# A change to a kernel

A Trainium2 kernel in raw Bass. Each change is traced through the code before it is run; then its result is given, and at the end why.

## The inputs

From the reference program:

~~~python
D_MODEL = 1024
BATCH = 1
SEQ = 512
DEPTH = 2
DEC_BATCH = 8
DEC_SEQ = 8
PAST_LEN = 1024
PAGE_SIZE = 128
HEAD_DIM = 64
GLA_HEADS = D_MODEL // 256
GLA_DV = 64
GLA_DK = 32
GLA_RANK = 16
GLA_TAU = 16.0
HGRN_HEADS = D_MODEL // 256
HGRN_DK = 64
HGRN_DV = 64
ATT_HEADS = D_MODEL // 128
DILATED_GROUPS = ((128, 1), (512, 4), (2048, 16))
WINDOW_MAX = 2048
ROT_DIM = HEAD_DIM // 4
ROPE_THETA = 500000.0
CHUNK = 64
D_FF = 2816
N_EXPERTS = 8
TOP_K = 2
D_FF_EXPERT = 1408
EPS = 1e-6
MIX_WIDTH = GLA_HEADS * GLA_DV + HGRN_HEADS * HGRN_DV + ATT_HEADS * HEAD_DIM
IN_SPLITS = (
    GLA_HEADS * GLA_DK,
    GLA_HEADS * GLA_DK,
    GLA_HEADS * GLA_DV,
    GLA_RANK,
    GLA_HEADS * GLA_DV,
    HGRN_HEADS * HGRN_DK,
    HGRN_HEADS * HGRN_DK,
    HGRN_HEADS * HGRN_DV,
    HGRN_HEADS * HGRN_DV,
    ATT_HEADS * HEAD_DIM,
    ATT_HEADS * HEAD_DIM,
    ATT_HEADS * HEAD_DIM,
)
N_IN = sum(IN_SPLITS)
N_DENSE = (DEPTH + 1) // 2
N_MOE = DEPTH // 2
~~~

The reference program's inputs, by name, type and shape:

~~~text
x_prompt: float32 [1, 512, 1024]
x_sample: float32 [8, 8, 1024]
state_gla: float32 [2, 8, 4, 32, 64]
state_hgrn: float32 [2, 8, 4, 64, 64]
cache_k_win: float32 [2, 8, 1024, 8, 64]
cache_v_win: float32 [2, 8, 1024, 8, 64]
norm_mix_g: float32 [2, 1024]
w_in: float32 [2, 1024, 3344]
gla_w_gate_up: float32 [2, 16, 128]
gla_b_gate: float32 [2, 128]
gla_norm_g: float32 [2, 64]
hgrn_lb_logits: float32 [2, 256]
hgrn_norm_g: float32 [2, 64]
attn_q_norm_g: float32 [2, 64]
attn_k_norm_g: float32 [2, 64]
w_out: float32 [2, 1024, 1024]
norm_ffn_g: float32 [2, 1024]
ffn_w_gate: float32 [1, 1024, 2816]
ffn_w_up: float32 [1, 1024, 2816]
ffn_w_down: float32 [1, 2816, 1024]
moe_w_router: float32 [1, 1024, 8]
moe_w_gate: float32 [1, 8, 1024, 1408]
moe_w_up: float32 [1, 8, 1024, 1408]
moe_w_down: float32 [1, 8, 1408, 1024]
~~~

## The kernel

This version passes the check below. Parts that the changes do not touch are left out, as marked.

~~~python
from contextlib import ExitStack
import numpy as np
import concourse.bass as bass
from concourse import mybir
F32 = mybir.dt.float32
F32R = mybir.dt.float32r
U32 = mybir.dt.uint32
ALU = mybir.AluOpType
ACT = mybir.ActivationFunctionType
AX = mybir.AxisListType
P = 128
D_MODEL, SEQ, DEPTH, NB, DEC, PAST = 1024, 512, 2, 8, 8, 1024
NS = NB * DEC
T = SEQ + NS
HALF = T // 2
KC = D_MODEL // P
TT = SEQ // P
EPS = 1e-6
HEADS_A = HEADS_B = 4
DK_A, DK_B, DV, DH = 32, 64, 64, 64
# ... lines 21 to 23 left out
FE = 11
EXPERTS = (2, 8)
# ... lines 26 to 28 left out
R = 6
SLOT = FE * P
# ... lines 31 to 48 left out
NFEAT = sum(HAS_W)
NV = 8
U_IN = NV + NFEAT
U_OUT = KC
U_EXP = 2 * FE + KC
RING0 = [0, U_IN + U_OUT + EXPERTS[0] * U_EXP]
NVU = NV - 2
UD0 = [0, NVU + U_OUT + EXPERTS[0] * U_EXP]
UD_ITEMS = UD0[1] + NVU + U_OUT
# ... lines 58 to 64 left out
N_ROW = 1 + SUB
ITEM_AT = {x: n for n, x in enumerate(ITEMS)}
CAP = 160
N_EXP = 8
# ... lines 69 to 86 stand in the diff
          ("mask8", NS), ("ident", P), ("bones", P),
          ("rot", P), ("reset", T), ("maskb", NB), ("riota", 8), ("before", P), ("slots", MAX_ITEMS), ("tokens", TT + 1), ("heads4", 4), ("heads2", 2),
          ("to_row", P + BLK - 1), ("of_row16", P), ("of_row8", NS)]
COFF, _o = {}, 0
# ... lines 91 to 160 left out
    return np.ascontiguousarray(np.concatenate([c[n].astype(np.float32) for n, _ in CONSTS], 1))
def build(nc, d):
    ctx = ExitStack()
    with ctx:
        def sb(name, cols):
            return ctx.enter_context(nc.sbuf_tensor(name, [P, cols], F32))
        def sem(name):
            return ctx.enter_context(nc.semaphore(name))
        def tiles(ap, n):
            return ap.rearrange("p (n t) -> p n t", n=n)
        X = tiles(sb("residual", KC * T), KC)
        ring = tiles(sb("weight_ring", R * SLOT), R)
        C = sb("constants", NCONST)
        const = {n: C[:, o:o + w] for n, (o, w) in COFF.items()}
# ... lines 175 to 178 left out
        item_tab = ctx.enter_context(nc.sbuf_tensor("item_table", [1, MAX_ITEMS + 2], mybir.dt.int32))
        N_LIN, N_SCR = 13 * T, 12736
        N_PROJ = 7 * T
        with ExitStack() as over:
            over.enter_context(nc.sbuf_tensor("below_proj_1", [P, (TT + 1) * D_MODEL + N_LIN], F32))
            Ph = tiles(over.enter_context(nc.sbuf_tensor("proj_in_hi", [P, KC * T], F32R)), KC)
            over.enter_context(nc.sbuf_tensor("below_proj_2", [P, 8 * T + N_PROJ], F32))
            Pl = tiles(over.enter_context(nc.sbuf_tensor("proj_in_lo", [P, KC * T], F32R)), KC)
            Uh, Ul = (tiles(over.enter_context(nc.sbuf_tensor(n, [P, 2 * 1024], F32R)), 2) for n in ("proj_weights_hi", "proj_weights_lo"))
        with ExitStack() as over:
            Hh, Hl = (tiles(over.enter_context(nc.sbuf_tensor(n, [P, KC * T], F32R)), KC) for n in ("ffn_in_hi", "ffn_in_lo"))
# ... lines 190 to 195 stand in the diff
        G = tiles(LIN[:, 9 * T:13 * T], 4)
        H = tiles(sb("normed_or_mixed", KC * T), KC)
        mix = H
        qk_ = sb("attn_qk", 8 * T)
        QK = tiles(qk_, 8)
        SCR = sb("scratch", N_SCR)
# ... lines 202 to 204 left out
        def carve(base, *sizes):
            out, o = [], 0
            for s in sizes:
                out.append(base[:, o:o + s])
                o += s
            return out
# ... lines 211 to 241 left out
        S = H[:, 4:8, :].rearrange("p a t -> p (a t)")[:, 0:CT * 4 * DV].rearrange("p (c k v) -> p c k v", c=CT, k=4)
# ... lines 243 to 255 left out
        N_STEP = TT * (AH // 2)
        PTs = tiles(pt_, 2)
        Os = LIN[:, 7168:7168 + P]
        Qs = LIN[:, 6144:7168].rearrange("p (b h q) -> p b h q", b=NB, h=4)
# ... lines 260 to 278 stand in the diff
        xd = nc.dram_tensor("normed_rows", (T + CAP, D_MODEL), F32, kind="Internal").ap()
        tab = nc.dram_tensor("slot_table", ((MAX_ITEMS + 1) * CAP, 2), U32, kind="Internal").ap()
        ps = ctx.enter_context(nc.psum_tensor("ps", [P, 8, 512], F32))
        def pair(k):
# ... lines 283 to 285 left out
        router_in = sem("router_in")
        x_in, c_in, rest_in, w_land = [sem(f"x_in{i}") for i in range(4)], sem("vectors_in"), sem("consts_in"), [sem(f"weights_in{i}") for i in range(R)]
        s0_in = [sem("gla_state_in"), sem("hgrn_state_in")]
        piece_in = [sem(f"cache_piece_in{i}") for i in range(NPC)]
        stored_s, shifted = sem("states_out"), sem("caches_shifted")
        stored_kv = sem("new_kv_out")
        lb_exp, lb_ready, eps_ready, kt_zero = (sem(n) for n in ("lb_exp", "lb_ready", "eps_ready", "kt_zeroed"))
        sq_ready, sq_used, rinv_ready, h_ready = (sem(n) for n in ("sq_ready", "sq_used", "rinv_ready", "h_ready"))
        h_odd = sem("odd_h_lo_ready")
        v_ready, v_half = sem("v_ready"), sem("v_product")
        unit_done, pe_job, act_job, dve_job = (sem(n) for n in ("unit_done", "pe_job", "act_job", "dve_job"))
        out_evac = sem("out_evac")
        dch, ach = sem("dve_chain"), sem("act_chain")
        lf_abs, lf_ready = sem("lf_abs"), sem("logf_ready")
# ... lines 300 to 306 left out
        upd_done, s_ready, vbd_ready, vbd_used, supd_done, sn_ready = (sem(n) for n in (
            "upd_done", "s_ready", "vbd_ready", "vbd_used", "supd_done", "sn_ready"))
        o_done, osq_ready, oss_done, orinv_ready, mixl_ready = (sem(n) for n in (
            "o_done", "osq_ready", "oss_done", "orinv_ready", "mixl_ready"))
        sc_done, sc_free, mx_ready, p_ready, pn_ready, pt_ps, pt_ready, pv_done, mixc_ready = (sem(n) for n in (
            "sc_done", "sc_free", "mx_ready", "p_ready", "pn_ready", "pt_ps", "pt_ready", "pv_done", "mixc_ready"))
        qs_ready, spv_half, os_ready, os_turned = (sem(n) for n in ("qs_ready", "spv_half", "sample_out_ready", "sample_out_turned"))
        ssc_done, ssc_free, smx_ready, sp_ready, spt_ps, spt_ready, spv_done, smix_ready = (sem(n) for n in (
            "ssc_done", "ssc_free", "smx_ready", "sp_ready", "spt_ps", "spt_ready", "spv_done", "smix_ready"))
        sig_ready = sem("sig_ready")
        pf_ready, phi_ready, uhi_ready, u_split = (sem(n) for n in (
            "proj_float_ready", "proj_hi_ready", "proj_weights_hi_ready", "proj_weights_split"))
        hf_ready, hhi_ready, whi_ready, w_split, prod_ready, hidhi_ready, hidlo_ready = (sem(n) for n in (
            "h_float_ready", "h_hi_ready", "weights_hi_ready", "weights_split", "hidden_float", "hidden_hi", "hidden_lo"))
        xtok_ps, xtok_ready, htok_ps, htok_ready, rexp, rexp_done, chosen, ranked, coded, items_ready = (
            sem(n) for n in ("xtok_ps", "xtok_ready", "htok_ps", "htok_ready", "gate_diff", "gate_exp", "chosen", "ranked",
                             "coded", "items_ready"))
        lt_done, lt_ready, rl_done = sem("logits_by_expert"), sem("logits_by_expert_copied"), sem("logits_done")
        spare_in, xd_in, tab_in = sem("spare_rows_in"), sem("normed_rows_out"), sem("slot_table_filled")
# ... lines 326 to 334 stand in the diff
        def pf_ffn(L):
            return PF0[L] + U_OUT
        released = []
        for L in range(DEPTH):
            for half in range(2):
# ... lines 340 to 346 stand in the diff
            n = piece_order.index((b, part))
            return L * len(piece_order) + n, n % NPC
        last_piece, piece_count = {}, {}
        uses, user = [0] * NPC, [None] * NPC
        for L in range(DEPTH):
            for b, part in piece_order:
                m, slot = cache_piece(L, b, part)
# ... lines 354 to 357 left out
        def piece_landed(eng, L, b, part):
            m, slot = cache_piece(L, b, part)
            eng.wait_ge(piece_in[slot], 16 * piece_count[m])
            return pieces[slot]
        Y_FIRST = 16 * (TT + 1 + 1)
# ... lines 363 to 366 left out
        def _(sp):
# ... lines 368 to 386 left out
            for L in range(DEPTH):
# ... lines 388 to 405 left out
                for u in range(U_OUT):
# ... lines 407 to 410 left out
                    if u == R - 1:
# ... lines 412 to 417 left out
                        for at, (b, part) in enumerate(piece_order):
# ... lines 419 to 422 left out
                            m, slot = cache_piece(L, b, part)
                            if at >= NPC:
                                _, bb, pp = last_piece[m]
                                sp.wait_ge((ssc_done, ssc_done, spv_half, spv_done)[pp], L * NB + bb + 1)
                            if part < 2:
                                sp.dma_start(tiles(pieces[slot], 2), d["kcache"][L, b][:, 2 * part:2 * part + 2]).then_inc(piece_in[slot], 16)
                            else:
                                k = 4 * (part - 2)
                                sp.dma_start(tiles(pieces[slot], 4), d["vcache"][L, b][:, k:k + 4]).then_inc(piece_in[slot], 16)
# ... lines 432 to 434 left out
                with sp.Fori(0, EXPERTS[L]) as e:
                    for j in range(U_EXP):
                        s = (base_ring + j) % R
                        sp.wait_ge(unit_done, e * U_EXP + (base_ud + j - R + 1))
                        if j < 2 * FE:
                            src = d["w_gu"][bass.ds(e * (2 * FE) + j, 1)].rearrange("o p c -> (o p) c")
                            sp.dma_start(ring[:, s, 0:1024], src).then_inc(w_land[s], 16)
                            if j % 2 == 0 and j < 20:
                                shift(e * 5 + (3 + j // 4), (j // 2) % 2)
                        else:
                            src = d["w_dn"][bass.ds(e * KC + (j - 2 * FE), 1)].rearrange("o p c -> (o p) c")
# ... lines 446 to 451 stand in the diff
                sp.dma_start(d["y"][tt * P:tt * P + rows], X_tok[0:rows, tt, :]).then_inc(y_first, 16)
            for tt in range(TT + 1):
# ... lines 454 to 473 stand in the diff
        def _(pool):
            pool.wait_ge(rest_in, 16)
            for L in range(DEPTH):
                for c in range(KC):
                    pool.wait_ge(phi_ready, L * KC + c + 1)
                    nc.gpsimd.tensor_tensor(Pl[:, c, :], sq[:, c % 4, :], Ph[:, c, :], ALU.subtract).then_inc(h_ready, 1)
                for u in range(2):
                    pool.wait_ge(*released[RING0[L] + U_IN + u - R])
# ... lines 482 to 572 left out
            def load_slots(rows):
                for st, w in PART:
                    pool.dma_start(got[st][0:w], rows(st * P, w)).then_inc(rows_in, 16)
            def fetch():
                for st, w in PART:
                    nc.gpsimd.indirect_dma_start(XT[st][0:w], None, xd, by_rows(got[st][0:w, 0:1])).then_inc(x_land, 16)
            def add_rows(done):
                for st, w in PART:
                    nc.gpsimd.indirect_dma_start(d["y"], by_rows(put[st][0:w, 0:1]), YT[st][0:w], None,
                                                 compute_op=ALU.add).then_inc(done, 16)
# ... lines 583 to 590 left out
            load_slots(lambda o, w: tab[o:o + w])
            pool.wait_ge(rows_in, 32)
            pool.wait_ge(xd_in, 16 * (TT + 1))
            fetch()
# ... lines 595 to 623 stand in the diff
        @block.scalar
        def _(act):
            chain = [0]
            def link(op):
# ... lines 628 to 630 left out
            def norm(k, buf, out, wait_x, between=lambda c: None):
                for c in range(KC):
# ... lines 633 to 636 left out
                    nc.scalar.activation(buf[:, c % 4, :], X[:, c, :], ACT.Square).then_inc(sq_ready, 1)
                act.wait_ge(sq_used, KC * k + KC)
                link(nc.scalar.activation(split(out), pair(0), ACT.Ln, bias=eps_col, scale=1.0 / D_MODEL))
                nc.scalar.activation(out, out, ACT.Exp, scale=-0.5).then_inc(rinv_ready, 1)
# ... lines 641 to 644 left out
            for L in range(DEPTH):
# ... lines 646 to 663 left out
                for n in range(10):
# ... lines 665 to 668 left out
                    half, tt = n // 5, n % 5
# ... lines 670 to 674 left out
                for n, (kind, i) in enumerate(JOBS):
# ... lines 676 to 686 left out
                    src = pair((n + 1) % 4)
# ... lines 688 to 816 left out
                if L == 0:
# ... lines 818 to 821 left out
                    for e in range(EXPERTS[0]):
# ... lines 823 to 825 left out
                        for j in range(U_EXP):
# ... lines 827 to 829 left out
                            if j < 2 * FE and j % 2 == 0:
                                act.wait_ge(unit_done, e * U_EXP + (ud_ffn(0) + j + 1))
                                if i >= 2:
                                    act.wait_ge(prod_ready, e * FE + (i - 1))
                                nc.scalar.activation(split(ft[:, i % 2, :]), pair(j % 4), ACT.Silu).then_inc(sig_ready, 1)
                            elif j < 2 * FE:
                                act.wait_ge(prod_ready, e * FE + (i + 1))
                                nc.scalar.activation(hidh[:, i, :], ft[:, 2 + i % 2, :], ACT.Copy).then_inc(hidhi_ready, 1)
            for tt in range(TT + 1):
                rows = P if tt < TT else NS
                act.wait_ge(xtok_ps, tt + 1)
                k = 2 + 2 * (tt % 3)
                nc.scalar.activation(X_tok[0:rows, tt, :].rearrange("p (a c) -> p a c", a=2), ps[0:rows, k:k + 2, :],
                                     ACT.Copy).then_inc(xtok_ready, 1)
            act.wait_ge(stored_kv, 2 * 16 * (2 + 2 * NB))
            for tt in range(TT + 1):
                rows = P if tt < TT else NS
                act.wait_ge(htok_ps, tt + 1)
                k = 2 * (tt % 2)
                nc.scalar.activation(H_tok[0:rows, tt, :].rearrange("p (a c) -> p a c", a=2), ps[0:rows, 4 + k:6 + k, :],
# ... lines 850 to 890 stand in the diff
                for a in range(2):
                    op = nc.tensor.matmul(out_pair[:, a, :], w, rhs[:, a * HALF:a * HALF + HALF], start=k == 0, stop=k == kn - 1)
                return op
            def gemm3(out, w, r, k, kn):
# ... lines 895 to 897 left out
            def landed(n):
                pe.wait_ge(w_land[n % R], 16 * (n // R + 1))
                return ring[:, n % R, :]
            def split_unit(n, kn):
                L = n >= RING0[1]
                u = n - RING0[L]
                pe.wait_ge(u_split, L * U_IN + u + 1)
# ... lines 905 to 913 left out
            for L in range(DEPTH):
# ... lines 915 to 973 left out
                        nc.tensor.transpose(ps[:, 1, c * P:c * P + P], kd[:, c * P:c * P + P], const["ident"])
# ... lines 975 to 977 left out
                    nc.tensor.transpose(ps[0:NS, KDS_BANK[ct], o:o + P], kd[:, SEQ:T], const["ident"]).then_inc(kdt_ps, 1)
# ... lines 979 to 1136 left out
                                op = nc.tensor.transpose(ps[:, 4 + h, kb * P:kb * P + P], Pp[i][:, h, kb * P:kb * P + P], const["ident"])
# ... lines 1138 to 1148 left out
                            nc.tensor.transpose(ps[:, 3 + c // 4, (c % 4) * P:(c % 4) * P + P], Ps[:, q, c:PAST:8], const["ident"])
                        nc.tensor.transpose(ps[0:NS, 5, 0:P], Ps[:, q, PAST:PAST + NS], const["ident"]).then_inc(spt_ps, 1)
                    if b >= 2:
                        pe.wait_ge(os_ready, NB * L + b - 1)
                        nc.tensor.transpose(ps[:, 6 + b % 2, 0:P], Os, const["ident"]).then_inc(os_turned, 1)
# ... lines 1154 to 1200 left out
                def ffn_products(j, k, kn, w):
                    src = (Hh, Hl) if j < 2 * FE else (hidh, hidl)
# ... lines 1203 to 1264 left out
                op = nc.tensor.transpose(ps[0:rows, 2, tt * 8:tt * 8 + 8], LT[:, tt * P:tt * P + rows], const["ident"][0:8, 0:8])
# ... lines 1266 to 1270 left out
            nc.tensor.matmul(ps[:, 0, 0:40], const["before"], M, start=True, stop=True, skip_group_check=True)
            for t2 in range(TT + 1):
                n = TT + 1 - t2
                op = nc.tensor.matmul(ps[:, 0, t2 * 8 + 8:48].rearrange("p (n e) -> p n e", e=8), const["ones"],
                                      M[:, t2 * 8:t2 * 8 + 8].rearrange("p (o e) -> p o e", o=1).to_broadcast([P, n, 8]),
                                      start=False, stop=True, skip_group_check=True)
            op.then_inc(ranked, 1)
# ... lines 1278 to 1328 stand in the diff
            n_chain = [0]
            def link(op):
                op.then_inc(dch, 1)
                n_chain[0] += 1
                dve.wait_ge(dch, n_chain[0])
# ... lines 1334 to 1338 left out
            v.tensor_tensor(LB[:, 26:28], l1, LB[:, 28:30], ALU.subtract).then_inc(lb_ready, 1)
# ... lines 1340 to 1355 left out
            for L in range(DEPTH):
# ... lines 1357 to 1371 left out
                for n, (kind, i) in enumerate(JOBS):
# ... lines 1373 to 1384 left out
                    src = pair((n + 1) % 4)
# ... lines 1386 to 1643 left out
            lg, eq, first, second, both, code = t3(0), t3(40), t3(95), t3(135), t3(176), t3(216)
# ... lines 1645 to 1689 left out
            of_item = RW[0:1, 320 + MAX_ITEMS * 8:320 + MAX_ITEMS * 9]
            link(v.tensor_reduce(of_item, tab, AX.X, ALU.add))
            link(v.tensor_scalar(of_item, of_item, float(N_EXP - 1), None, ALU.min))
            v.tensor_copy(item_tab[0:1, 0:MAX_ITEMS], of_item)
# ... lines 1694 to 1708 stand in the diff
        k, n = w.shape
        return f(w.reshape(k // P, P, n // P, P).transpose(2, 1, 0, 3).reshape(n // P, P, k))
    out = {"consts": shape_constants()}
    no_slots = np.zeros(((MAX_ITEMS + 1) * CAP, 2), np.uint32)
# ... lines 1713 to 1731 left out
    out["w_out"] = np.stack([unit(i["w_out"][L]) for L in range(DEPTH)])
    half = FE * P
    gates, ups, downs = [], [], []
    for h in range(2):
# ... lines 1736 to 1745 stand in the diff
    out["lb_logits"] = f(i["hgrn_lb_logits"].reshape(DEPTH, 2, P).transpose(2, 0, 1).reshape(P, 4))
    cols = []
    for L in range(DEPTH):
        cols += [i["norm_mix_g"][L].reshape(KC, P).T, i["norm_ffn_g"][L].reshape(KC, P).T, i["gla_b_gate"][L].reshape(P, 1)]
# ... lines 1750 to 1786 left out
~~~

## The check

Each version is built for the chip and then run in the instruction-level simulator with its race detector on. The run must end, and the outputs must be finite and agree with the reference within bounds. A version can fail by a data race, a semaphore race, a deadlock, NaN or inf, wrong values, a read of memory that it has not written, or a refusal by the build. The simulator fills memory that was never written with NaN and refuses most reads of bytes that still belong to an earlier tile. The race detector takes semaphore waits and drains, with what follows from them, as order. Queue order serves between TensorE's matmuls and transposes, except in the row-tile case below; on another engine it does not order a compute instruction's write after an earlier compute instruction's read, whatever the distance. It also counts as data races, when nothing orders them, two engines on one PSUM bank and 32-partition quadrant, reads included; two matmuls from different row tiles of one tiling mode into one bank and quadrant; and two Pool instructions in which different Q7 cores both read or both write the same 16 partitions, the cores being counted from each operand's start partition. A wait on an engine's compute instruction covers its earlier compute instructions. Most reads of SBUF or PSUM bytes last written under another tensor's name are refused, padding included.

## Change 1, to the kernel above

~~~diff
--- before.py
+++ after.py
@@ -69,18 +69,19 @@
 PER_EXP = -(-T // CAP)
 MAX_ITEMS = N_EXP + 2 * T // CAP
 CAP2 = CAP - P
-UNITS = []
-for _f in range(FE + 1):
-    if _f < FE:
-        UNITS += [("gate", _f), ("up", _f)]
-    if _f >= 1:
-        UNITS.append(("down", _f - 1))
-U_ITEM = len(UNITS)
+CH = FE * P // 4
+HID = 2 * CH
+TURNED = (range(0, HID // P), range(HID // P, FE))
+U_FIRST = 2 * KC + len(TURNED[0])
+U_BODY = 2 * KC + FE
+NR = 9
+NW = 3
+assert U_BODY % NR == 0 and U_FIRST % NW == 0 and (U_BODY - U_FIRST) % R == 0
+UNIT_WIDTH = [4 * CH] * KC + [D_MODEL] * len(TURNED[1]) + [4 * CH] * KC + [D_MODEL] * len(TURNED[0])
+FIRST_WIDTH = UNIT_WIDTH[0:KC] + UNIT_WIDTH[KC + len(TURNED[1]):]
 NSPLIT = 3
 AHEAD = 2
 assert U_EXP % NSPLIT == 0
-UNIT_AT = {u: n for n, u in enumerate(UNITS)}
-SLOT_USES = [len(range(s, U_ITEM, R)) for s in range(R)]
 CT = 3
 CT_HEADS = (4, 2, 2)
 CONSTS = [("ones", P), ("lnc", SEQ), ("smask", PAST), ("smask_new", NB * NS), ("cos", T), ("sin", T), ("mask16", P),
@@ -190,6 +191,12 @@
             hidh, hidl = (tiles(over.enter_context(nc.sbuf_tensor(n, [P, FE * T], F32R)), FE) for n in ("hidden_hi", "hidden_lo"))
             ft = tiles(over.enter_context(nc.sbuf_tensor("ffn_temps", [P, 4 * T], F32)), 4)
             Wh, Wl = (tiles(over.enter_context(nc.sbuf_tensor(n, [P, NSPLIT * SLOT], F32R)), NSPLIT) for n in ("weights_hi", "weights_lo"))
+        with ExitStack() as over:
+            over.enter_context(nc.sbuf_tensor("below_expert_1", [P, (TT + 1) * D_MODEL + N_LIN + KC * T + 64], F32))
+            HTh, HTl = (tiles(over.enter_context(nc.sbuf_tensor(n, [P, FE * P], F32R)), FE) for n in ("hidden_turned_hi", "hidden_turned_lo"))
+            over.enter_context(nc.sbuf_tensor("below_expert_2", [P, 8 * T - 64 - 2 * FE * P], F32))
+            EWh, EWl = (tiles(over.enter_context(nc.sbuf_tensor(n, [P, NW * SLOT], F32R)), NW) for n in ("expert_weights_hi", "expert_weights_lo"))
+            Xh, Xl = (tiles(over.enter_context(nc.sbuf_tensor(n, [P, KC * P], F32R)), KC) for n in ("item_in_hi", "item_in_lo"))
         V = tiles(sb("values", (TT + 1) * D_MODEL), TT + 1)
         LIN = sb("linear", N_LIN)
         Q, K, B = (tiles(LIN[:, i * 3 * T:(i + 1) * 3 * T], 3) for i in range(3))
@@ -260,19 +267,26 @@
         sqf = tiles(LIN[:, 4096:4096 + 4 * T], 4)
         rinv_f = LIN[:, 4096 + 4 * T:4096 + 5 * T]
         H_tok = V
-        xg_, hidg_, tg_, yt_ = carve(SCR, KC * CAP, FE * CAP, 2 * CAP, KC * CAP)
-        Xg, hidg, tg, Yt = tiles(xg_, KC), tiles(hidg_, FE), tiles(tg_, 2), tiles(yt_, KC)
+        x_few = tiles(SCR[:, 2 * NW * SLOT + 2 * KC * P:2 * NW * SLOT + 2 * KC * P + KC * CAP2], KC)
+        ht_few = tiles(qk_[:, 64 + 2 * FE * P:64 + 2 * FE * P + FE * CAP2], FE)
+        FEW_AT = 2 * P
+        hid_rows = [LIN[0:w, n * FE * P:(n + 1) * FE * P] for n, w in enumerate((P, CAP - P))]
+        gate_a, gate_b, gate_few = carve(LIN[:, 2 * FE * P:2 * FE * P + 3 * CH], CH, CH, CH)
         X_tok = tiles(LIN[:, 0:(TT + 1) * D_MODEL], TT + 1)
         XT = [H_tok[:, st, :] for st in range(2)]
         RW = LIN[:, 5120:5120 + 512]
         WRT = LIN[:, 7040:7104]
         LT = LIN[0:8, 5696:5696 + T]
         h_ = H.rearrange("p a t -> p (a t)")
+        x_ = X.rearrange("p a t -> p (a t)")
+        first_slot = (RING0[1] + U_IN + U_OUT) % R
+        by_use = [ring[:, (first_slot + q) % R, :] for q in range(R)] + [x_[:, q * SLOT:q * SLOT + SLOT] for q in range(NR - R)]
+        slots = [by_use[(q + U_FIRST) % NR] for q in range(NR)]
         YT = [h_[:, st * D_MODEL:(st + 1) * D_MODEL] for st in range(2)]
         slot_of = qk_[:, 0:16].bitcast(U32)
         pick_f = qk_[:, 16:16 + 4 * (TT + 1)].rearrange("p (r t c) -> p r t c", r=2, c=2)
         pick_u = qk_[:, 16:16 + 4 * (TT + 1)].bitcast(U32).rearrange("p (r t c) -> p r t c", r=2, c=2)
-        got = [qk_[:, 40 + 2 * st:42 + 2 * st].bitcast(U32) for st in range(2)]
+        got, kept = ([qk_[:, o + 2 * st:o + 2 + 2 * st].bitcast(U32) for st in range(2)] for o in (40, 48))
         put = [qk_[:, 44 + 2 * st:46 + 2 * st].bitcast(U32) for st in range(2)]
         slot_w = [qk_[:, 45 + 2 * st:46 + 2 * st] for st in range(2)]
         PART = ((0, P), (1, CAP2))
@@ -326,9 +340,14 @@
         y_first, y_added, last_added = sem("residual_rows_out"), sem("item_rows_added"), sem("last_item_rows_added")
         pool_at = sem("pool_program_at")
         rows_in, x_land, put_ready = sem("item_slots_in"), sem("item_rows_in"), sem("item_slots_kept")
-        silu_ready, hid_ready, yt_ready, ytok_ps, ytok_ready = (sem(n) for n in (
-            "silu_ready", "hid_ready", "yt_ready", "ytok_ps", "ytok_ready"))
-        xg_ps, xg_ready = sem("item_rows_turned"), sem("item_in_ready")
+        ew_in = [sem(f"expert_unit_in{q}") for q in range(NR)]
+        ew_hi, ew_split = sem("expert_unit_hi"), sem("expert_unit_split")
+        silu_ready, hid_ready, ht_ps, ht_hi, ht_ready = (sem(n) for n in (
+            "gates_ready", "hidden_rows_ready", "hidden_in_psum", "hidden_rounded", "hidden_split"))
+        xg_ps, xg_hi, xg_ready = sem("item_rows_turned"), sem("item_rounded"), sem("item_split")
+        xg_few = sem("item_few_rows_copied")
+        put_moved = sem("item_slots_moved")
+        ytok_ready = sem("item_out_rows")
         block = ctx.enter_context(nc.Block())
         def ud_ffn(L):
             return UD0[L] + NVU + U_OUT
@@ -340,7 +359,17 @@
                 released += [(unit_done, UD0[L] + 3 * half + u + 1) for u in range(3)] + [(v_half, 10 * L + 5 * half + 5)]
             released += [(pe_job, L * NJ + n + 1) for n in range(NJ) if HAS_W[n]]
             released += [(unit_done, UD0[L] + NVU + u + 1) for u in range(U_OUT + (EXPERTS[0] * U_EXP if L == 0 else 0))]
-        landings = [len(range(s, len(released), R)) for s in range(R)]
+        def item_unit(before, j):
+            return j if before is None else before * U_BODY + (U_FIRST + j)
+        def unit_slot(before, j):
+            return (j + NR - U_FIRST % NR if before is None else j) % NR
+        def unit_landed(eng, before, j):
+            q = unit_slot(before, j)
+            if before is None:
+                eng.wait_ge(ew_in[q], 16 * ((j + NR - U_FIRST % NR) // NR + (q >= NR - U_FIRST % NR)))
+            else:
+                eng.wait_ge(ew_in[q], before * (16 * U_BODY // NR) + 16 * ((U_FIRST + NR - U_FIRST % NR) // NR + j // NR + (q >= NR - U_FIRST % NR)))
+            return slots[q]
         piece_order = [(b - (part >= 2), part) for b in range(NB + 1) for part in range(4)
                        if 0 <= b - (part >= 2) < NB]
         def cache_piece(L, b, part):
@@ -446,6 +475,26 @@
                             sp.dma_start(ring[:, s, :], src).then_inc(w_land[s], 16)
             sp.wait_ge(unit_done, UD0[1] + NVU + 1)
             sp.dma_start(WRT, d["w_router"]).then_inc(router_in, 16)
+            def load_unit(before, j, kind, src):
+                n = item_unit(before, j)
+                if before is None and j < R:
+                    sp.wait_ge(unit_done, UD_ITEMS - R + j + 1)
+                elif before is None and j < NR:
+                    sp.wait_ge(xtok_ps, TT + 1)
+                    sp.wait_ge(h_ready, 4 * KC)
+                else:
+                    sp.wait_ge(unit_done, n + (UD_ITEMS - (NR - 1)))
+                w = 4 * CH if kind == "gu" else D_MODEL
+                q = unit_slot(before, j)
+                sp.dma_start(slots[q][:, 0:w], src.rearrange("o p c -> (o p) c")).then_inc(ew_in[q], 16)
+            def gate_up_rows(before, j0, x, half):
+                for k in range(KC):
+                    load_unit(before, j0 + k, "gu", d["w_gu_moe"][bass.ds(x * (2 * KC) + (half * KC + k), 1)])
+            def down_rows(before, j0, x, half):
+                for m, f in enumerate(TURNED[half]):
+                    load_unit(before, j0 + m, "dn", d["w_dn_moe"][bass.ds(x * FE + f, 1)])
+            for k in range(R):
+                load_unit(None, k, "gu", d["w_gu_moe"][k:k + 1])
             for tt in range(TT + 1):
                 rows = P if tt < TT else NS
                 sp.wait_ge(xtok_ready, tt + 1)
@@ -454,20 +503,24 @@
                 rows = P if tt < TT else NS
                 sp.wait_ge(htok_ready, tt + 1)
                 sp.dma_start(xd[tt * P:tt * P + rows], H_tok[0:rows, tt, :]).then_inc(xd_in, 16)
-            sp.wait_ge(unit_done, UD_ITEMS)
+            for k in range(R, KC):
+                load_unit(None, k, "gu", d["w_gu_moe"][k:k + 1])
+            for k in range(KC):
+                load_unit(None, KC + k, "gu", d["w_gu_moe"][KC + k:KC + k + 1])
+            for m, f in enumerate(TURNED[0]):
+                load_unit(None, 2 * KC + m, "dn", d["w_dn_moe"][f:f + 1])
             sp.wait_ge(items_ready, 1)
-            n_items = sp.value_load(item_tab[0:1, MAX_ITEMS:MAX_ITEMS + 1], min_val=N_EXP, max_val=MAX_ITEMS)
-            with sp.Fori(0, n_items) as i:
-                x = sp.value_load(item_tab[0:1, bass.ds(i, 1)], min_val=0, max_val=N_EXP - 1)
-                for j, (kind, f) in enumerate(UNITS):
-                    s = j % R
-                    last = j - R if j >= R else max(range(s, U_ITEM, R)) - U_ITEM
-                    sp.wait_ge(unit_done, i * U_ITEM + (UD_ITEMS + last + 1))
-                    if kind == "down":
-                        src = d["w_dn_moe"][bass.ds(x * FE + f, 1)]
-                    else:
-                        src = d["w_gu"][bass.ds(x * (2 * FE) + (EXPERTS[0] * 2 * FE + 2 * f + (kind == "up")), 1)]
-                    sp.dma_start(ring[:, s, 0:1024], src.rearrange("o p c -> (o p) c")).then_inc(w_land[s], 16)
+            last_item = sp.value_load(item_tab[0:1, MAX_ITEMS + 1:MAX_ITEMS + 2], min_val=N_EXP - 1, max_val=MAX_ITEMS - 1)
+            with sp.Fori(0, last_item) as before:
+                xp = sp.value_load(item_tab[0:1, bass.ds(before, 1)], min_val=0, max_val=N_EXP - 1)
+                x = sp.value_load(item_tab[0:1, bass.ds(before + 1, 1)], min_val=0, max_val=N_EXP - 1)
+                gate_up_rows(before, 0, x, 0)
+                down_rows(before, KC, xp, 1)
+                gate_up_rows(before, KC + len(TURNED[1]), x, 1)
+                down_rows(before, 2 * KC + len(TURNED[1]), x, 0)
+            for m, f in enumerate(TURNED[1]):
+                g = (N_EXP - 1) * FE + f
+                load_unit(last_item, m, "dn", d["w_dn_moe"][g:g + 1])
             sp.wait_ge(shifted, 16 * 2 * DEPTH * NB)
             sp.wait_ge(last_added, 32)
         @block.gpsimd
@@ -595,29 +648,36 @@
             pool.wait_ge(y_first, Y_FIRST)
             pool.wait_ge(items_ready, 1)
             last_item = pool.value_load(item_tab[0:1, MAX_ITEMS + 1:MAX_ITEMS + 2], min_val=N_EXP - 1, max_val=MAX_ITEMS - 1)
-            def item(i, before):
+            def keep_slots(i, before):
+                pool.sem_inc(pool_at, 1)
                 if before is not None:
-                    pool.wait_ge(x_land, i * 32 + 32)
-                    pool.wait_ge(ytok_ready, i)
+                    for st, w in PART:
+                        op = nc.gpsimd.tensor_copy(put[st][0:w], kept[st][0:w])
+                    op.then_inc(put_moved, 1)
+                    pool.wait_ge(put_moved, i)
                     pool.sem_inc(pool_at, 1)
-                    add_rows(y_added)
-                    pool.wait_ge(y_added, before * 32 + 32)
-                    pool.sem_inc(pool_at, 1)
-                else:
-                    pool.wait_ge(x_land, 32)
                 for st, w in PART:
-                    op = nc.gpsimd.tensor_copy(put[st][0:w], got[st][0:w])
+                    op = nc.gpsimd.tensor_copy(kept[st][0:w], got[st][0:w])
                 op.then_inc(put_ready, 1)
                 pool.wait_ge(put_ready, i + 1)
+            def item(i, before):
+                pool.wait_ge(x_land, i * 32 + 32)
+                keep_slots(i, before)
                 load_slots(lambda o, w: tab[bass.ds(i * CAP + (CAP + o), w)])
                 pool.wait_ge(rows_in, i * 32 + 64)
                 pool.wait_ge(xg_ps, i + 1)
                 pool.sem_inc(pool_at, 1)
                 fetch()
+                if before is not None:
+                    pool.wait_ge(ytok_ready, i)
+                    pool.sem_inc(pool_at, 1)
+                    add_rows(y_added)
+                    pool.wait_ge(y_added, before * 32 + 32)
             item(0, None)
             with pool.Fori(0, last_item) as before:
                 item(before + 1, before)
             pool.wait_ge(x_land, last_item * 32 + 64)
+            keep_slots(last_item + 1, last_item)
             pool.wait_ge(ytok_ready, last_item + 1)
             pool.sem_inc(pool_at, 1)
             add_rows(last_added)
@@ -850,41 +910,66 @@
                                      ACT.Copy).then_inc(htok_ready, 1)
             act.wait_ge(rexp, 1)
             nc.scalar.activation(RW[:, 80:85], RW[:, 80:85], ACT.Exp).then_inc(rexp_done, 1)
-            def copy_xg(count):
+            def round_unit(before, j, w):
+                slot = unit_landed(act, before, j)
+                if not (before is None and j < NW):
+                    act.wait_ge(unit_done, item_unit(before, j) + (UD_ITEMS - NW + 1))
+                nc.scalar.activation(EWh[:, j % NW, 0:w], slot[:, 0:w], ACT.Copy).then_inc(ew_hi, 1)
+            for j in range(NW):
+                round_unit(None, j, FIRST_WIDTH[j])
+            def copy_in(count):
                 act.wait_ge(xg_ps, count)
-                for k in range(0, KC, 3):
-                    m = min(3, KC - k)
-                    op = nc.scalar.activation(Xg[:, k:k + m, :], ps[:, 5 + k // 3, 0:m * CAP].rearrange("p (k s) -> p k s", k=m), ACT.Copy)
-                op.then_inc(xg_ready, 1)
-            def copy_tok(count):
-                act.wait_ge(ytok_ps, count)
-                act.wait_ge(put_ready, count)
-                for (st, w), bank in zip(PART, (5, 0)):
-                    op = nc.scalar.activation(YT[st][0:w].rearrange("p (a c) -> p a c", a=2), ps[0:w, bank:bank + 2, :], ACT.Copy,
-                                              scale=slot_w[st][0:w])
+                for b in range(2):
+                    nc.scalar.activation(Xh[:, 4 * b:4 * b + 4, :], tiles(ps[:, 3 + b, :], 4), ACT.Copy).then_inc(xg_hi, 1)
+                nc.scalar.activation(x_few, tiles(ps[:, 2, 0:KC * CAP2], KC), ACT.Copy).then_inc(xg_few, 1)
+            def copy_out(count):
+                act.wait_ge(put_ready, count + 1)
+                nc.scalar.activation(YT[0].rearrange("p (a c) -> p a c", a=2), ps[:, 5:7, :], ACT.Copy, scale=slot_w[0])
+                for c in range(4):
+                    r = slice(32 * c, 32 * c + 32)
+                    op = nc.scalar.activation(YT[1][0:CAP2, 256 * c:256 * c + 256], ps[r, 7, 0:256], ACT.Copy, scale=slot_w[1][0:CAP2])
                 op.then_inc(ytok_ready, 1)
-            def item(i, before):
-                for f in range(FE):
-                    act.wait_ge(unit_done, i * U_ITEM + (UD_ITEMS + UNIT_AT[("up", f)] + 1))
-                    if f >= 2:
-                        act.wait_ge(hid_ready, i * FE + (f - 1))
-                    nc.scalar.activation(tg[:, f % 2, :], ps[:, 3 + f % 2, 0:CAP], ACT.Silu).then_inc(silu_ready, 1)
-                    if f == 0 and before is not None:
-                        copy_tok(i)
-                act.wait_ge(unit_done, i * U_ITEM + (UD_ITEMS + UNIT_AT[("up", FE - 1)] + 1))
-                copy_xg(i + 2)
-                act.wait_ge(unit_done, i * U_ITEM + (UD_ITEMS + U_ITEM))
-                for k in range(0, KC, 3):
-                    m = min(3, KC - k)
-                    op = nc.scalar.activation(Yt[:, k:k + m, :], ps[:, k // 3, 0:m * CAP].rearrange("p (k s) -> p k s", k=m), ACT.Copy)
-                op.then_inc(yt_ready, 1)
-            copy_xg(1)
+            def gates(before, j):
+                act.wait_ge(unit_done, item_unit(before, j) + (UD_ITEMS + 1))
+                nc.scalar.activation(gate_a, ps[:, 0, 0:CH], ACT.Silu).then_inc(silu_ready, 1)
+                nc.scalar.activation(gate_b, ps[:, 1, 0:CH], ACT.Silu).then_inc(silu_ready, 1)
+                nc.scalar.activation(gate_few[0:DH], ps[0:DH, 4, 0:CH], ACT.Silu).then_inc(silu_ready, 1)
+            def copy_hidden(step, half):
+                act.wait_ge(ht_ps, step + 1)
+                f = TURNED[half]
+                nc.scalar.activation(HTh[:, f[0]:f[3] + 1, :], tiles(ps[:, 0, :], 4), ACT.Copy).then_inc(ht_hi, 1)
+                nc.scalar.activation(HTh[:, f[4]:f[-1] + 1, :], tiles(ps[:, 1, 0:(len(f) - 4) * P], len(f) - 4), ACT.Copy)
+                nc.scalar.activation(ht_few[:, f[0]:f[-1] + 1, :], tiles(ps[:, 1, FEW_AT:FEW_AT + len(f) * CAP2], len(f)), ACT.Copy).then_inc(ht_hi, 1)
+            def item(before):
+                first = before is None
+                i = 0 if first else before + 1
+                n_units, n_prev = (U_FIRST, 0) if first else (U_BODY, len(TURNED[1]))
+                gated = (KC - 1, 2 * KC + n_prev - 1)
+                turned = (KC - 1 if first else KC + 1, 2 * KC + n_prev + 1)
+                for j in range(n_units):
+                    if j in gated:
+                        gates(before, j)
+                    w = (FIRST_WIDTH if first else UNIT_WIDTH) + UNIT_WIDTH
+                    round_unit(before, j + NW, w[j + NW])
+                    if j in turned:
+                        half = turned.index(j)
+                        copy_hidden(i * 2 + half, half)
+                        if half:
+                            copy_in(i + 2)
+                    if j == KC + n_prev - 1 and not first:
+                        copy_out(i)
+            copy_in(1)
+            act.wait_ge(y_first, Y_FIRST)
             act.wait_ge(items_ready, 1)
             last_item = act.value_load(item_tab[0:1, MAX_ITEMS + 1:MAX_ITEMS + 2], min_val=N_EXP - 1, max_val=MAX_ITEMS - 1)
-            item(0, None)
+            item(None)
             with act.Fori(0, last_item) as before:
-                item(before + 1, before)
-            copy_tok(last_item + 1)
+                item(before)
+            for m in range(len(TURNED[1])):
+                if m + NW < len(TURNED[1]):
+                    round_unit(last_item, m + NW, D_MODEL)
+            act.wait_ge(unit_done, item_unit(last_item, len(TURNED[1]) - 1) + (UD_ITEMS + 1))
+            copy_out(last_item + 1)
         @block.tensor
         def _(pe):
             def gemm(out_pair, w, rhs, k, kn):
@@ -1278,51 +1363,73 @@
             def gather(count):
                 pe.wait_ge(x_land, count * 32)
                 for k in range(KC):
-                    o = (k % 3) * CAP
-                    nc.tensor.transpose(ps[:, 5 + k // 3, o:o + P], XT[0][:, k * P:k * P + P], const["ident"])
+                    nc.tensor.transpose(ps[:, 3 + k // 4, k % 4 * P:k % 4 * P + P], XT[0][:, k * P:k * P + P], const["ident"])
                 for k in range(KC):
-                    o = (k % 3) * CAP
-                    op = nc.tensor.transpose(ps[:, 5 + k // 3, o + P:o + CAP], XT[1][0:CAP2, k * P:k * P + P], const["ident"][0:CAP2, 0:CAP2])
+                    op = nc.tensor.transpose(ps[:, 2, k * CAP2:k * CAP2 + CAP2], XT[1][0:CAP2, k * P:k * P + P], const["ident"][0:CAP2, 0:CAP2])
                 op.then_inc(xg_ps, 1)
-            def transpose_out(count):
-                pe.wait_ge(yt_ready, count)
+            PASSES = ((0, 0), (0, 1), (1, 0))
+            def rows_by_weights(before, j, x, few, outs, few_out, first, last):
+                pe.wait_ge(ew_split, item_unit(before, j) + 1)
+                w, whole = [t[:, j % NW, :] for t in (EWh, EWl)], slots[unit_slot(before, j)]
+                c = few_out.shape[-1]
+                for o, out in outs:
+                    for n, (a, b) in enumerate(PASSES):
+                        nc.tensor.matmul(out, x[a], w[b][:, o:o + out.shape[-1]], start=first and n == 0, stop=last and n == 2)
+                for m in range(4):
+                    op = nc.tensor.matmul(few_out[32 * m:32 * m + 32], few, whole[:, m * c:m * c + c], start=first, stop=last)
+                op.then_inc(unit_done, 1)
+            def gate_up(before, j0):
                 for k in range(KC):
-                    nc.tensor.transpose(ps[:, 5 + k // 4, (k % 4) * P:(k % 4) * P + P], Yt[:, k, 0:P], const["ident"])
-                for k in range(KC):
-                    op = nc.tensor.transpose(ps[0:CAP2, k // 4, (k % 4) * P:(k % 4) * P + P], Yt[:, k, P:CAP], const["ident"])
-                op.then_inc(ytok_ps, 1)
-            def item(i, before):
-                pe.wait_ge(xg_ready, i + 1)
-                for j, (kind, f) in enumerate(UNITS):
-                    s = j % R
-                    if kind == "down" and f == 0 and before is not None:
-                        pe.wait_ge(ytok_ready, i)
-                    if (kind, f) == ("down", KC):
+                    rows_by_weights(before, j0 + k, [x[:, k, :] for x in (Xh, Xl)], x_few[:, k, :],
+                                    [(c * CH, ps[:, c, 0:CH]) for c in range(4)], ps[:, 4, 0:CH], k == 0, k == KC - 1)
+            def down(before, j, f):
+                rows_by_weights(before, j, [x[:, f, :] for x in (HTh, HTl)], ht_few[:, f, :],
+                                [(512 * n, ps[:, 5 + n, :]) for n in range(2)], ps[:, 7, 0:256], f == 0, f == FE - 1)
+            def turn_hidden(step, half):
+                pe.wait_ge(hid_ready, step + 1)
+                for k, f in enumerate(TURNED[half]):
+                    nc.tensor.transpose(ps[:, k // 4, k % 4 * P:k % 4 * P + P], hid_rows[0][:, f * P:f * P + P], const["ident"])
+                for k, f in enumerate(TURNED[half]):
+                    o = FEW_AT + k * CAP2
+                    op = nc.tensor.transpose(ps[:, 1, o:o + CAP2], hid_rows[1][:, f * P:f * P + P], const["ident"][0:CAP2, 0:CAP2])
+                op.then_inc(ht_ps, 1)
+            def item(before):
+                first = before is None
+                i = 0 if first else before + 1
+                pe.wait_ge(xg_ready, i * 2 + 2)
+                pe.wait_ge(xg_few, i + 1)
+                if not first:
+                    pe.wait_ge(ht_ready, before * 4 + 4)
+                gate_up(before, 0)
+                j = KC
+                if not first:
+                    for m, f in enumerate(TURNED[1]):
+                        if m == 2:
+                            turn_hidden(i * 2, 0)
+                        down(before, j + m, f)
+                    j += len(TURNED[1])
+                else:
+                    turn_hidden(0, 0)
+                pe.wait_ge(ht_ready, i * 4 + 2)
+                gate_up(before, j)
+                j += KC
+                if not first:
+                    pe.wait_ge(ytok_ready, i)
+                for m, f in enumerate(TURNED[0]):
+                    if m == 2:
+                        turn_hidden(i * 2 + 1, 1)
                         gather(i + 2)
-                    pe.wait_ge(w_land[s], i * (16 * SLOT_USES[s]) + 16 * (landings[s] + j // R + 1))
-                    w = ring[:, s, 0:1024].rearrange("p (k c) -> p k c", k=KC)
-                    if kind != "down":
-                        if f >= 2:
-                            pe.wait_ge(hid_ready, i * FE + (f - 1))
-                        o = CAP * (kind == "up")
-                        for k in range(KC):
-                            op = nc.tensor.matmul(ps[:, 3 + f % 2, o:o + CAP], w[:, k, :], Xg[:, k, :], start=k == 0, stop=k == KC - 1)
-                    else:
-                        pe.wait_ge(hid_ready, i * FE + (f + 1))
-                        for k in range(KC):
-                            op = nc.tensor.matmul(ps[:, k // 3, (k % 3) * CAP:(k % 3) * CAP + CAP], w[:, k, :], hidg[:, f, :],
-                                                  start=f == 0 and k % 3 == 0, stop=f == FE - 1, skip_group_check=True)
-                    op.then_inc(unit_done, 1)
-                    if (kind, f) == ("up", 0) and before is not None:
-                        transpose_out(i)
+                    down(before, j + m, f)
             idle_products(100, 1)
             gather(1)
             pe.wait_ge(items_ready, 1)
             last_item = pe.value_load(item_tab[0:1, MAX_ITEMS + 1:MAX_ITEMS + 2], min_val=N_EXP - 1, max_val=MAX_ITEMS - 1)
-            item(0, None)
+            item(None)
             with pe.Fori(0, last_item) as before:
-                item(before + 1, before)
-            transpose_out(last_item + 1)
+                item(before)
+            pe.wait_ge(ht_ready, last_item * 4 + 4)
+            for m, f in enumerate(TURNED[1]):
+                down(last_item, m, f)
         @block.vector
         def _(dve):
             v = nc.vector
@@ -1694,15 +1801,60 @@
             v.tensor_copy(item_tab[0:1, MAX_ITEMS:MAX_ITEMS + 1], upto[0:1, 7:8])
             v.tensor_scalar(item_tab[0:1, MAX_ITEMS + 1:MAX_ITEMS + 2], upto[0:1, 7:8], -1.0, None, ALU.add).then_inc(items_ready, 1)
             dve.wait_ge(coded, 1)
+            for j in range(NW):
+                q = unit_slot(None, j)
+                dve.wait_ge(ew_hi, j + 1)
+                v.tensor_tensor(EWl[:, j, :], slots[q], EWh[:, j, :], ALU.subtract).then_inc(ew_split, 1)
             dve.wait_ge(items_ready, 1)
             last_item = dve.value_load(item_tab[0:1, MAX_ITEMS + 1:MAX_ITEMS + 2], min_val=N_EXP - 1, max_val=MAX_ITEMS - 1)
-            def item(i):
-                for f in range(FE):
-                    dve.wait_ge(silu_ready, i * FE + (f + 1))
-                    v.tensor_tensor(hidg[:, f, :], tg[:, f % 2, :], ps[:, 3 + f % 2, CAP:2 * CAP], ALU.mult).then_inc(hid_ready, 1)
-            item(0)
+            def remainder(before, j, w):
+                q = unit_slot(before, j)
+                dve.wait_ge(ew_hi, item_unit(before, j) + 1)
+                v.tensor_tensor(EWl[:, j % NW, 0:w], slots[q][:, 0:w], EWh[:, j % NW, 0:w], ALU.subtract).then_inc(ew_split, 1)
+            def hidden(step, half):
+                o = half * HID
+                few = hid_rows[1]
+                dve.wait_ge(silu_ready, step * 3 + 1)
+                v.tensor_tensor(hid_rows[0][:, o:o + CH], ps[:, 2, 0:CH], gate_a, ALU.mult)
+                dve.wait_ge(silu_ready, step * 3 + 2)
+                v.tensor_tensor(hid_rows[0][:, o + CH:o + HID], ps[:, 3, 0:CH], gate_b, ALU.mult)
+                dve.wait_ge(silu_ready, step * 3 + 3)
+                v.tensor_tensor(few[:, o:o + CH], ps[64:96, 4, 0:CH], gate_few[0:32], ALU.mult)
+                v.tensor_tensor(few[:, o + CH:o + HID], ps[96:128, 4, 0:CH], gate_few[32:64], ALU.mult).then_inc(hid_ready, 1)
+            def hidden_remainder(step, half):
+                for b in range(2):
+                    f = TURNED[half][4 * b:4 * b + 4]
+                    dve.wait_ge(ht_hi, step * 2 + b + 1)
+                    v.tensor_tensor(HTl[:, f[0]:f[-1] + 1, :], tiles(ps[:, b, 0:len(f) * P], len(f)), HTh[:, f[0]:f[-1] + 1, :],
+                                    ALU.subtract).then_inc(ht_ready, 1)
+            def in_remainder(count):
+                for b in range(2):
+                    dve.wait_ge(xg_hi, count * 2 + b - 1)
+                    v.tensor_tensor(Xl[:, 4 * b:4 * b + 4, :], tiles(ps[:, 3 + b, :], 4), Xh[:, 4 * b:4 * b + 4, :],
+                                    ALU.subtract).then_inc(xg_ready, 1)
+            def item(before):
+                first = before is None
+                i = 0 if first else before + 1
+                n_units, n_prev = (U_FIRST, 0) if first else (U_BODY, len(TURNED[1]))
+                gated = (KC - 1, 2 * KC + n_prev - 1)
+                turned = (KC - 1 if first else KC + 1, 2 * KC + n_prev + 1)
+                for j in range(n_units):
+                    if j in gated:
+                        hidden(i * 2 + gated.index(j), gated.index(j))
+                    w = (FIRST_WIDTH if first else UNIT_WIDTH) + UNIT_WIDTH
+                    remainder(before, j + NW, w[j + NW])
+                    if j in turned:
+                        half = turned.index(j)
+                        hidden_remainder(i * 2 + half, half)
+                        if half:
+                            in_remainder(i + 2)
+            in_remainder(1)
+            item(None)
             with dve.Fori(0, last_item) as before:
-                item(before + 1)
+                item(before)
+            for m in range(len(TURNED[1])):
+                if m + NW < len(TURNED[1]):
+                    remainder(last_item, m + NW, D_MODEL)
 def lay_inputs(i):
     f = np.ascontiguousarray
     def unit(w):
@@ -1736,10 +1888,10 @@
         gates.append(i["ffn_w_gate"][0][:, h * half:(h + 1) * half])
         ups.append(i["ffn_w_up"][0][:, h * half:(h + 1) * half])
         downs.append(i["ffn_w_down"][0][h * half:(h + 1) * half])
-    gates += list(i["moe_w_gate"][0])
-    ups += list(i["moe_w_up"][0])
     out["w_gu"] = np.concatenate([np.stack([unit(g), unit(u)], 1).reshape(2 * FE, P, D_MODEL) for g, u in zip(gates, ups)], 0)
     out["w_dn"] = np.concatenate([unit(w) for w in downs], 0)
+    moe = np.stack([i["moe_w_gate"][0].reshape(N_EXP, KC, P, 2, HID), i["moe_w_up"][0].reshape(N_EXP, KC, P, 2, HID)], 4)
+    out["w_gu_moe"] = f(moe.transpose(0, 3, 1, 2, 4, 5).reshape(N_EXP * 2 * KC, P, 2 * HID))
     out["w_dn_moe"] = f(i["moe_w_down"][0].reshape(N_EXP * FE, P, D_MODEL))
     out["w_router"] = f(i["moe_w_router"][0].reshape(KC, P, 8).transpose(1, 0, 2).reshape(P, 64))
     out["w_up"] = f(i["gla_w_gate_up"].transpose(1, 0, 2).reshape(RANK, DEPTH * P))
~~~

### Trace

1. Hunks in order.
 - Constants: CH=352, HID=704, TURNED=(0..4, 5..10), U_FIRST=21, U_BODY=27, NR=9, NW=3; unit widths 1408 or 1024.
 - Overlays: HTh/HTl, EWh/EWl, Xh/Xl as F32R.
 - Carving: x_few, ht_few, hid_rows, gates, `slots` (six ring slots, three in X), `kept`.
 - Semaphores: ew_in[9], ew_hi, ew_split, gates, ht_*, xg_*, put_moved.
 - Helpers item_unit, unit_slot, unit_landed.
 - SP: loads in unit order, plus a tail.
 - Pool: `keep_slots`, fetch before add.
 - ACT: rounding, gates, copies.
 - PE: token-major products in banks 0-4, down in 5-7, gather in 2-4.
 - DVE: remainders and hidden products.
 - Host: w_gu_moe.

2. Asserts and space. 27%9=0, 21%3=0, (27-21)%6=0. The overlay prefix is 5120+7488+4608+64 columns, so HTh/HTl sit at qk 64..2880. The next pad, 4608-64-2816=1728, ends qk. EWh/EWl take SCR 0..8448, Xh/Xl 8448..10496, x_few 10496..10752 of 12736. ht_few is qk 2880..3232. `kept` is qk 48..52, clear of put (44..48) and HTh (64). Gates end at LIN 3872, below RW at 5120. X slots take 4224 of 4608. Nothing overlaps.

3. Does unit order agree with slots? `unit_slot(None, j)` is (j+6)%9 and `slots[q]` is by_use[(q+3)%9], so j=0..5 meet the ring slots from first_slot and j=6..8 meet X. The ring wait `UD_ITEMS - R + j + 1` names the last user of each. Body unit 0 is item_unit 21, slot 0; unit_slot(None,21)=27%9=0 agrees.

4. Landing counts. j=0: q=6, 16*(0+1). j=9: q=6, 16*(1+1). j=20: q=8, 16*(2+1), from units 2, 11, 20. j=21 through None: q=0, 48, from 3, 12, 21; the body form with before=0 gives 48 too. Body j=6: q=6, 64, the fourth use. Each trip adds 48 = three uses. Reuse waits for n-8 units, which is unit n-9 done. That matmul follows ew_split, hence both the ACT and DVE reads, so the slot is free.

5. X slots: could X still be read? SP waits `xtok_ps, TT + 1` and `h_ready, 4 * KC`, the last transpose and the last norm's outputs. The full producers of h_ready are left out; the printed Pool line gives KC per layer, and two norms over two layers fit the total 32.

6. Widths after the last item. In the final trip ACT rounds units 27..29 with UNIT_WIDTH[0..2]=1408, but SP's tail loads are "dn", 1024 wide. Are columns 1024..1407 unwritten? Slots 0..2 had gate/up units before (first item j=3,4,5), written under the same tensor names, and no later load can touch them. EW columns past 1024 are never used by `down`. The stale columns are harmless.

7. EWh rotation. Unit n waits for unit_done of n-3 (`- NW + 1`). The PE product waited for ew_split, so DVE's read of EWh is past as well. DVE's EWl write waits ew_hi, which follows that wait. The early EWh writes start after `rexp`, when routing continues on DVE. The visible routing columns are in RW in LIN, not SCR; operands of `idle_products` are left out.

8. First item, stepping the engines. Unit 7 done: ACT gates, DVE hidden(0,0), hid_ready=1, PE turn_hidden(0,0), ht_ps=1. ACT copies after rounding unit 10, DVE remainders raise ht_ready to 2, and PE goes on to units 8..15. Units 16 and 17 run before turn_hidden(1,1); ACT's j=17 needs only unit 17 done, then waits ht_ps=2. Split 18..20 precede DVE's hidden_remainder, so PE can proceed. No cycle.

9. Body trip. Gates at 7 and 21, turned at 9 and 23. PE turns before units 10 and 24, after 8,9 and 22,23. ACT needs unit 9 or 23 done first: consistent. `ht_ready` 4*before+4 covers both steps of the previous item, and i*4+2 the first step of this one.

10. PSUM banks. Gates read banks 0, 1 and 4 quadrants 0-1. DVE takes bank 2 after silu 1, bank 3 after silu 2, bank 4 after silu 3, so in the gates and hidden products ACT and DVE share no bank and quadrant. The second ht_hi sits on the last ACT read of bank 1, so DVE's bank 1 read follows all ACT reads. gather overwrites 2-4 after the same hid_ready. The next gate_up waits xg_ready, xg_few and ht_ready. Router logits in bank 2 precede gather(1): x_land follows the slot table built from them.

11. Accumulation. Banks 5,6,7 begin at f=0 and end at f=10 in the next item, with no other write there between. In bank 7 the four few-row products start in four different quadrants. The Trainium skill's PSUM page makes the zero region bank × quadrant, so no start clears another's bits. All use K=128, thus one row tile. copy_out(i) at j=13 comes after round_unit waited for unit 13, the last f; PE's next f=0 waits `ytok_ready, i`.

12. Operands. The few transposes use a 32×32 identity on 32 rows. `few[:, ...]` takes one PSUM and one SBUF input from different quadrants; the VectorE page's quadrant warning concerns two SBUF inputs, so it does not bind. Column positions 0/32/64/96 are legal by the TensorE page. copy_out reads ps[32c..] with scale at partition 0; the Trainium skill does not say that ScalarE forbids this. F32R operands are written by ACT or DVE as F32R, and few products are F32 on both sides.

13. HT and hid reuse. Half 0 of HTh is rewritten while PE reads f=7..10 of the old half 1: disjoint. Half 1 is rewritten after ht_ps, which follows units 8..13. hid_rows and gate tiles are rewritten after a unit_done past the transposes and hid_ready. Xh is rewritten after xg_ps, past both gate_up passes.

14. Pool. Item i: x_land 32(i+1), put←kept, wait put_moved=i, kept←got, put_ready=i+1, load got, rows_in 32i+64, xg_ps i+1, fetch, ytok_ready i, add. ACT's copy_out(i) waits put_ready i+1, so slot_w belongs to item i-1, the one in banks 5-7. YT is free, since item i-1 waited y_added for item i-2. PE's gather(i+2) needs the fetch issued before ytok_ready: no cycle. The tail raises put_ready to last+2, which copy_out(last+1) wants. LIN is free of the residual rows because ACT waits y_first before gates.

15. Values. moe rows are (expert, half, k) with 704 gate then 704 up columns, so banks 0,1 are gates and 2,3 ups; the few quadrants follow in that order. `gate_up_rows` uses x, and half 1 of down uses xp. Item 0 fixed to expert 0 and the tail to expert 7 agree with at least one item per expert in order. Three passes keep the precision.

16. Weighing: no fault was found. The riskiest new access is the DMA of weights into X, closed by `sp.wait_ge(h_ready, 4 * KC)` with the xtok_ps wait. The early EWh write and the cross-quadrant scale in copy_out leave some doubt. The forecast is that the version passes.

Verdict before the run: it passes the check (chance of passing: 75 in 100).

### Result

The version passed the check. It also gave the right result on a Trainium2 chip.

## Why change 1 passed

A near version failed with a data race:

~~~text
PsumBankConflict: PSUM bank conflict (core 0): Activation READ(ps) and the earlier PE WRITE(ps) both use PSUM bank 2, partitions 0-31, and nothing orders them: the earlier instruction is PE instruction #8695 and engine Activation is only synchronized with PE instructions through #8679.
Prior Instruction I-13179 :  PE Matmult out=[dt.float32@ps_set+1440:[[4096, 128], [1, 32]]] in=[dt.float32@constants_set+3520:[[4985, 32], [1, 32]], dt.float32@values_set+1920:[[5120, 32], [1, 128]]] start_tensor_calc=True stop_tensor_calc=True is_transpose=True tile_size=(32, 128) tile_position=(0, 0)  update:S[item_rows_turned]++1
[cut]
~~~

From that version to this one (the hunks that bear on the fault; 4 others are left out):

~~~diff
--- before.py
+++ after.py
@@ -270,5 +270,5 @@
         x_few = tiles(SCR[:, 2 * NW * SLOT + 2 * KC * P:2 * NW * SLOT + 2 * KC * P + KC * CAP2], KC)
         ht_few = tiles(qk_[:, 64 + 2 * FE * P:64 + 2 * FE * P + FE * CAP2], FE)
-        FEW_AT = HID // P * CAP2 + CAP2
+        FEW_AT = 2 * P
         hid_rows = [LIN[0:w, n * FE * P:(n + 1) * FE * P] for n, w in enumerate((P, CAP - P))]
         gate_a, gate_b, gate_few = carve(LIN[:, 2 * FE * P:2 * FE * P + 3 * CH], CH, CH, CH)
@@ -937,9 +937,8 @@
             def copy_hidden(step, half):
                 act.wait_ge(ht_ps, step + 1)
-                for b in range(2):
-                    f = TURNED[half][4 * b:4 * b + 4]
-                    nc.scalar.activation(HTh[:, f[0]:f[-1] + 1, :], tiles(ps[:, b, 0:len(f) * P], len(f)), ACT.Copy).then_inc(ht_hi, 1)
                 f = TURNED[half]
-                nc.scalar.activation(ht_few[:, f[0]:f[-1] + 1, :], tiles(ps[:, 2, 0:len(f) * CAP2], len(f)), ACT.Copy).then_inc(hid_few, 1)
+                nc.scalar.activation(HTh[:, f[0]:f[3] + 1, :], tiles(ps[:, 0, :], 4), ACT.Copy).then_inc(ht_hi, 1)
+                nc.scalar.activation(HTh[:, f[4]:f[-1] + 1, :], tiles(ps[:, 1, 0:(len(f) - 4) * P], len(f) - 4), ACT.Copy)
+                nc.scalar.activation(ht_few[:, f[0]:f[-1] + 1, :], tiles(ps[:, 1, FEW_AT:FEW_AT + len(f) * CAP2], len(f)), ACT.Copy).then_inc(ht_hi, 1)
             def item(before):
                 first = before is None
@@ -1367,6 +1366,5 @@
                     nc.tensor.transpose(ps[:, 3 + k // 4, k % 4 * P:k % 4 * P + P], XT[0][:, k * P:k * P + P], const["ident"])
                 for k in range(KC):
-                    o = FEW_AT + k * CAP2
-                    op = nc.tensor.transpose(ps[:, 2, o:o + CAP2], XT[1][0:CAP2, k * P:k * P + P], const["ident"][0:CAP2, 0:CAP2])
+                    op = nc.tensor.transpose(ps[:, 2, k * CAP2:k * CAP2 + CAP2], XT[1][0:CAP2, k * P:k * P + P], const["ident"][0:CAP2, 0:CAP2])
                 op.then_inc(xg_ps, 1)
             PASSES = ((0, 0), (0, 1), (1, 0))
@@ -1393,5 +1391,6 @@
                     nc.tensor.transpose(ps[:, k // 4, k % 4 * P:k % 4 * P + P], hid_rows[0][:, f * P:f * P + P], const["ident"])
                 for k, f in enumerate(TURNED[half]):
-                    op = nc.tensor.transpose(ps[:, 2, k * CAP2:k * CAP2 + CAP2], hid_rows[1][:, f * P:f * P + P], const["ident"][0:CAP2, 0:CAP2])
+                    o = FEW_AT + k * CAP2
+                    op = nc.tensor.transpose(ps[:, 1, o:o + CAP2], hid_rows[1][:, f * P:f * P + P], const["ident"][0:CAP2, 0:CAP2])
                 op.then_inc(ht_ps, 1)
             def item(before):
@@ -1414,5 +1412,4 @@
                     turn_hidden(0, 0)
                 pe.wait_ge(ht_ready, i * 4 + 2)
-                pe.wait_ge(hid_few, i * 2 + 1)
                 gate_up(before, j)
                 j += KC
~~~

The tightest place is in `item(before)` on TensorE: `turn_hidden(i * 2 + 1, 1)` is followed at once by `gather(i + 2)`, while ScalarE is still copying the turned hidden rows. Only the choice of banks separates them. `gather` writes banks 2, 3 and 4. `copy_hidden` reads banks 0 and 1, with the few rows at `ps[:, 1, FEW_AT:FEW_AT + len(f) * CAP2]`, columns 256 to 447 for six chunks.

The near version put those few rows in bank 2, columns 0 to 191, and the gathered few rows from column 192. The columns were disjoint but the bank was shared. The message fits exactly: 1440 = 2*512 + 192 + 7*32, the last `gather` transpose, which increments `item_rows_turned`. #8680 to #8695 are the 16 transposes of `gather`; the wait on `ht_ps` covers TensorE only through the last transpose of `turn_hidden`, #8679. The near wait `pe.wait_ge(hid_few, i * 2 + 1)` concerned half 0 and came earlier in the item.

In bank 1, the second `ht_hi` increment sits on the few-row copy, so `ht_ready` covers every ScalarE read before the next `gate_up` writes there. The deciding rule, in the message and the Trainium skill's PSUM page, is that two engines on one bank and quadrant need an order, whatever the columns.

The trace in hindsight. The forecast was right. Step 10 decided it: it put the gates, hidden rows and gather in their banks, recounted 256+192=448, and tied DVE's bank 1 read to the ScalarE copy through `ht_hi`. It never asked outright whether `gather` runs beside `copy_hidden`, though its bank lists answer that. Step 16 named the DMA into X as riskiest, not this place. Step 5 rested partly on left-out producers of `h_ready`, step 7 on the operands of `idle_products`, and step 10's router claim on left-out waits. Step 12's doubt, a scale at partition 0 beside a PSUM input at `32 * c`, is settled by the chip's right result; step 7's, on the early `EWh` write, is a question of order and is settled by the passed check with its race detector.

To carry over. When TensorE issues a second group of transposes right after a group that another engine is still copying out of PSUM, compare the banks and quadrants of the second group's writes with those of the pending copies, not the columns, and find the wait that joins them if they meet.
